# A change to a kernel

A Trainium2 kernel in raw Bass. Each change is traced through the code before it is run; then its result is given, and at the end why.

## The inputs

From the reference program:

~~~python
D_MODEL = 2048
BATCH = 1
SEQ = 256
DEPTH = 2
N_A_LAYERS = DEPTH // 2
N_B_LAYERS = DEPTH - N_A_LAYERS
S5_WIDTH = D_MODEL
S5_GROUP = 16
S5_GROUPS = S5_WIDTH // S5_GROUP
S5_STATE = 64
DT_MIN = 1e-3
DT_MAX = 1e-1
FOX_HEAD_DIM = 128
FOX_HEADS = D_MODEL // FOX_HEAD_DIM
FOX_WIDTH = FOX_HEADS * FOX_HEAD_DIM
Q_BLOCK = 128
RMS_EPS = 1e-6
NEG_INF = -1e30
F32 = jnp.float32
CHUNK = 64
EPS = 1e-6
NEG_INF_2 = -1e30
ROPE_BASE = 10000.0
RET_HEADS = 8
RET_DK = 128
RET_DV = 256
RET_QK_W = RET_HEADS * RET_DK
RET_V_W = RET_HEADS * RET_DV
MLA_HEADS = 16
MLA_Q_RANK = 512
MLA_KV_RANK = 512
MLA_NOPE = 128
MLA_ROPE = 64
MLA_DV = 128
MLA_V_W = MLA_HEADS * MLA_DV
N_BRANCH = 2
IN_SPLITS = (RET_QK_W, RET_QK_W, RET_V_W, RET_V_W, MLA_Q_RANK, MLA_KV_RANK, MLA_ROPE, MLA_V_W, N_BRANCH * D_MODEL)
D_IN = 2 * RET_QK_W + 2 * RET_V_W + MLA_Q_RANK + MLA_KV_RANK + MLA_ROPE + MLA_V_W + N_BRANCH * D_MODEL
_drawn_inputs = setup_inputs
def setup_inputs(seed=0):
    out = dict(first_inputs(seed))
    for name, value in second_inputs(seed + 1).items():
        if name != "x":
            out[name + "_2"] = value
    return out
def setup_inputs(seed=0):
    import zlib
    import numpy as np
    out = dict(_drawn_inputs(seed))
    spreads = {}
    factors = {'s5_a_re': 8.0,
     's5_b_glu': 8.0,
     'kv_norm': 3.648,
     'b_mod_2': 8.0,
     'g_norm_2': 8.0,
     'g_cq_2': 8.0,
     'g_ckv_2': 8.0,
     'w_uq_2': 5.787,
     'g_final_2': 2.82}
    for name, (base, spread) in spreads.items():
        noise = np.random.default_rng([zlib.crc32(name.encode()), seed]).standard_normal(out[name].shape)
        drawn = base * np.exp(spread * noise) if base else spread * noise
        out[name] = __import__('jax').numpy.asarray(drawn.astype(out[name].dtype))
    for name, factor in factors.items():
        out[name] = (out[name] * factor).astype(out[name].dtype)
    return out
~~~

## The kernel

This version passes the check below. Parts that the changes do not touch are left out, as marked.

~~~python
from contextlib import ExitStack
import math
import numpy as np
import concourse.bass as bass
from concourse import mybir
F32 = mybir.dt.float32
F32R = mybir.dt.float32r
I32 = mybir.dt.int32
ALU = mybir.AluOpType
ACT = mybir.ActivationFunctionType
AXX = mybir.AxisListType.X
P = 128
T = 256
D = 2048
KT = D // P
EPS = 1e-6
NEG = -1e30
GC, NS = 16, 64
PAIRS = D // GC // 2
CH = 4
NCH = T // CH
SG = 4
FOX_H, MLA_H, RET_H = 16, 16, 8
# ... lines 24 to 27 left out
BW = 2048
RAW, SPL = 4, 2
# ... lines 30 to 37 left out
def plan():
    jobs, b, t = {}, 0, 0
    for layer, names in ((None, FIRST_JOBS), (0, LAYER_JOBS), (1, LAYER_JOBS)):
        for name, nb in names:
            per = 1
# ... lines 43 to 54 stand in the diff
VECS = ["norm_pre0", "norm_pre1", "norm_post0", "norm_post1", "kv_norm", "s5_d", "b_glu", "g_final",
        "g_norm0", "g_norm1", "c"]
VEC_AT = {n: KT * i for i, n in enumerate(VECS)}
# ... lines 58 to 88 left out
def hybrid_program(nc, x_t, x_p, wstream, modstream, vecs, s5_adt, s5_b, s5_c, s5_cbd, s5_skip, fox_bf, positions,
                   eye, rope_inv, rope_swap, masks, decay, out):
    K = 1024
    BASE, TOP = 16512, 229344
    with ExitStack() as ctx:
        used = [BASE]
        def at(name, shape, dt, off):
            assert off + 4 * int(np.prod(shape[1:])) <= TOP, (name, off)
            return nc.alloc_sbuf_tensor_at(name, shape, dt, offset=off)
# ... lines 98 to 102 left out
        o_h, o_mod, o_stg, o_macc = take(16 * K), take(8 * K), take(8 * K), take(4 * K)
# ... lines 104 to 108 left out
        xs = at("xs", [P, KT, 2, T], F32R, o_xs)
        raw = [at(f"raw{i}", [P, BW], F32, o_raw + i * 8 * K) for i in range(RAW)]
        whi = [at(f"whi{i}", [P, BW], F32R, o_hi + i * 8 * K) for i in range(SPL)]
        wlo = [at(f"wlo{i}", [P, BW], F32R, o_lo + i * 8 * K) for i in range(SPL)]
        modw = [at(f"modw{i}", [P, MODW], F32, o_mod + i * 4 * K) for i in range(2)]
        modacc = at("modacc", [P, MODW], F32, o_macc)
        w1, w2, w3 = (at(f"w{i + 1}", [P, KT, T], F32, o_w[i]) for i in range(3))
        stg = at("stg", [P, 2, 4, T], F32, o_stg)
        ident = at("ident", [P, P], F32, take(512))
# ... lines 118 to 149 left out
        vtmp = [at(f"vtmp{i}", [P, PAIRS, GC], F32, o) for i, o in
                enumerate((o_w[2] + 4 * K, o_w[2] + 8 * K, o_w[2] + 12 * K, o_w[1] + 12 * K))]
        shift = at("shift", [P, NCH], F32, o_krope)
        ycs = [at(f"ycs{g}", [P, 4, CH, 4, 2, GC], F32, o) for g, o in
               enumerate((o_xs + 24 * K, o_xs + 16 * K, o_xs + 24 * K, o_macc))]
        mask = at("mask", [P, 2, 384], F32, o_cr + 12 * K)
        dmat = at("dmat", [P, RET_H, 384], F32, o_cr)
# ... lines 157 to 164 stand in the diff
        cks = at("cks", [P, 4, 2, T], F32R, o_h + 8 * K)
        qkv_b = at("qkv_b", [P, 12, T], F32, o_cr)
        ga_w = [at(f"ga_w{g}", [P, 4, T], F32, o) for g, o in enumerate((o_cr, o_cr + 4 * K, o_cr + 8 * K, o_stg))]
        stg_tiles = at("stg_tiles", [P, 8, T], F32, o_stg)
        zsig = at("zsig", [P, 4, T], F32, o_cr + 6 * K)
        angs = [at(f"angs{i}", [P, T], F32, o_stg + i * K) for i in range(4)]
        posi = at("posi", [P, T], I32, o_stg + 7 * K)
        acc = [ctx.enter_context(nc.psum_tensor(f"acc{i}", [P, 512], F32)) for i in range(2)]
        bank = [ctx.enter_context(nc.psum_tensor(f"bank{i}", [P, 512], F32)) for i in range(6)]
# ... lines 174 to 176 left out
        def sem(name):
            if name not in sems:
                sems[name] = ctx.enter_context(nc.semaphore(name))
            return sems[name]
# ... lines 181 to 205 left out
        def head_tile(g, t):
            if g % 2 == 0:
                return w1[:, t, :]
            return qkv_b[:, t, :] if t < 12 else w1[:, t + 2, :]
# ... lines 210 to 216 left out
        def blocks_of(eng, key, block, side=None, fresh=False):
            b0, _, nb, _ = JOBS[key]
# ... lines 219 to 224 left out
            first = fresh or key == (None, "u")
# ... lines 226 to 232 left out
            if final:
                for s in range(4):
                    block(nb - 4 + s, s)
        def tiles_of(key, j, s):
# ... lines 237 to 242 stand in the diff
            return 3 * RELEASES.index(key) + g + 1
        def before_last(side, early, last=KT - 1):
            def at_block(j):
                if side:
                    side(j)
                if j == last - 1:
                    early()
            return at_block
        def split_ahead(key, j):
            b0, _, nb, _ = JOBS[key]
# ... lines 253 to 262 stand in the diff
            return slice(PAIRS // SG * g, PAIRS // SG * (g + 1))
        def by_pair(first, ps, each):
            ap = s5c[:, first:first + 2, ps] if each else s5c[:, first:first + 1, ps]
# ... lines 266 to 282 left out
        def _(sp):
# ... lines 284 to 286 left out
            for dst, src in ((vec[:, :], vecs), (ident[:, :], eye), (swaps[:, :, :], rope_swap), (invf[:, :], rope_inv),
                             (bfv[:, :], fox_bf)):
                sp.dma_start(dst, src).then_inc(params_loaded, 16)
# ... lines 290 to 310 left out
        def _(pool):
# ... lines 312 to 326 left out
            def load(m, s):
                src = modstream[m] if isinstance(m, int) else modstream[bass.ds(m, 1), :, :].rearrange("a p n -> (a p) n")
                pool.dma_start(modw[s][:, :], src).then_inc(mod_loaded[s], 16)
# ... lines 330 to 338 left out
        def _(act):
            link = linked(act, "act_step")
            def split_hi(n, s):
                slot = s % RAW
                act.wait_ge(raw_loaded[slot], n * 4 + (16 - 4 * slot))
                act.activation(whi[s % SPL][:, :], raw[slot][:, :], ACT.Copy).then_inc(w_hi_done, 1)
            def hi_piece(n, of, q):
                if q == 0:
                    act.wait_ge(raw_loaded[n % RAW], 16 * (n // RAW + 1))
                c = slice(q * BW // of, (q + 1) * BW // of)
                ins = act.activation(whi[n % SPL][:, c], raw[n % RAW][:, c], ACT.Copy)
                ins.then_inc(w_hi_done if q == of - 1 else sem("w_hi_piece"), 1)
            def project(key, side=None, held=False):
# ... lines 352 to 361 stand in the diff
                        if positive(j, t - 1):
                            act.wait_ge(acc_summed, t - 1)
                        act.activation(acctmp[:, par % 2, :], acc[par % 2][:, T:2 * T], ACT.Copy).then_inc(acc_low_copied, 1)
                    if whole and split_ahead(key, j) and not (held and j == JOBS[key][2] - 1):
                        split_hi(j + (b0 + SPL), b0 + s + SPL)
                blocks_of(act, key, one, side)
            def z_copy(j, t):
# ... lines 369 to 372 left out
                act.activation(tile(w2, j), acc[t % 2][:, 0:T], ACT.Copy).then_inc(acc_summed, 1)
# ... lines 374 to 383 left out
            def squares(name, src, staging):
                for g in range(NSQUARES[name]):
                    if g >= 2:
                        act.wait_ge(sq_used, SQ_BEFORE[name] + g - 1)
                    act.activation(staging(g), src(g), ACT.Square).then_inc(sq_done, 1)
# ... lines 389 to 391 left out
            def split_x(name, src, dst, tiles, groups=None, key=None):
                if tiles:
                    act.wait_ge(acc_done, tiles)
                for g in groups or range(SPLIT_GROUPS[name]):
# ... lines 396 to 399 left out
                    act.activation(dst[:, 4 * g:4 * g + 4, 0, :], src(g), ACT.Copy).then_inc(x_hi_done, 1)
# ... lines 401 to 404 left out
            def attend_slot(a0, k, heads):
                if k + 1 < heads:
                    i, a = k + 1, a0 + k + 1
                    act.wait_ge(sem("att_max"), a + 1)
                    for n, (lo, hi) in enumerate(((0, 128), (128, 384))):
                        last = act.activation(smx[:, i % 2, lo:hi], smx[:, i % 2, lo:hi], ACT.Exp,
                                              bias=stat[:, i % 2, 2 + n:3 + n], accum_out=stat[:, i % 2, 4 + n:5 + n])
                    last.then_inc(sem("att_exp"), 1)
                if 0 <= k - 1 < heads:
                    i, a = k - 1, a0 + k - 1
# ... lines 415 to 422 stand in the diff
            act.activation(sm[2][:, :], sm[1][:, :], ACT.Exp).then_inc(sem("s5_mag"), 1)
            act.wait_ge(sem("s5_reduced"), 1)
# ... lines 425 to 431 left out
            for k in range(KT):
                last = act.activation(h[:, k, :], h[:, k, :], ACT.Copy, scale=vcol("norm_pre0")(k))
                if k % 4 == 3:
                    last.then_inc(sem("x_scaled"), 1)
# ... lines 436 to 453 left out
            def take_b(g, i):
                d, r = divmod(i, 2)
                act.wait_ge(sem("b_turned"), 8 * g + i + 1)
                src = bank[4 + i % 2][:, :].rearrange("p (k n) -> p k n", k=4)
                for m in range(2):
                    last = act.activation(bt[:, d, r, :, 64 * m:64 * m + 64], src[:, :, 64 * m:64 * m + 64], ACT.Copy,
                                          scale=half_mask(m))
                last.then_inc(sem("bt_ready"), 1)
            def take_k(g):
                act.wait_ge(sem("k_done"), 4 * (g + 1))
                src = bank[2][:, :].rearrange("p (d k c) -> p d k c", d=CH, k=4)
                for m in range(2):
                    c = slice(GC * m, GC * m + GC)
                    last = act.activation(kc[:, g, :, :, c], src[:, :, :, c], ACT.Copy, scale=half_mask(m))
                last.then_inc(sem("k_copied"), 1)
            def spread_k(g):
# ... lines 470 to 474 left out
                for j in range(4):
                    rows = slice(32 * j, 32 * j + 32)
                    last = act.activation(k128[rows, :, :, rows], kc[rows, g, :, :, :], ACT.Copy)
                last.then_inc(sem("k_spread"), 1)
# ... lines 479 to 509 left out
            def take_yc(g):
# ... lines 511 to 516 left out
                last.then_inc(sem("yc_first"), 1)
# ... lines 518 to 538 left out
            def glu_gate(g, tiles=range(4)):
                act.wait_ge(acc_summed, JOBS[(None, "glu")][1] + 4 * g + tiles[-1] + 1)
# ... lines 541 to 546 left out
            def glu_side(j):
                if j < 4:
                    if j >= 2:
                        act.wait_ge(sem("z_used"), j - 1)
                    act.activation(stg_half(j), group(w2)(j), ACT.Sigmoid).then_inc(sem("z_gate"), 1)
# ... lines 552 to 592 left out
            act.wait_ge(acc_summed, JOBS[(None, "foxz")][1])
            for g in range(4):
                act.activation(group(w3)(g), group(w3)(g), ACT.Copy, scale=FOX_SCALE).then_inc(sem("q_scaled"), 1)
            attend_slot(0, -1, FOX_H)
            def z_gate(g):
                act.wait_ge(acc_summed, JOBS[(None, "foxz")][1] + 4 * g + 4)
# ... lines 599 to 608 left out
            act.wait_ge(acc_done, JOBS[(None, "foxout")][1])
            for g in range(4):
                act.wait_ge(sem("silu_used"), g + 1)
                act.activation(xs[:, 4 * g:4 * g + 4, 0, :], group(w3)(g), ACT.Copy).then_inc(x_hi_done, 1)
            project((None, "foxout"), side=square_tile("post1", w1, acc_summed, JOBS[(None, "foxout")][1]))
            root("post1")
            for l in range(2):
# ... lines 616 to 622 left out
                    act.dma_start(dmat[:, :, :], decay).then_inc(sem("decay_loaded"), 16)
                else:
                    act.dma_start(dmat[:, :, :], decay).then_inc(sem("decay_loaded"), 16)
# ... lines 626 to 642 stand in the diff
                        act.wait_ge(sem("gn_centred"), 4 * l + g + 1)
                        act.activation(stg_half(0), group(w2)(g), ACT.Square).then_inc(sem("gn_squared"), 1)
                    if j % 4 == 1:
# ... lines 646 to 652 left out
                act.wait_ge(acc_summed, JOBS[(l, "rg")][1])
                project((l, "rg"), side=norm_side)
                def silu_side(j):
                    if j == 0:
                        act.wait_ge(acc_summed, JOBS[(l, "cq")][1])
# ... lines 658 to 662 left out
                def cq_side(j):
                    if j == 0:
                        act.wait_ge(sem("silu_used"), silu0 + 4)
                        act.dma_start(away["gated_retention"], w2[:, :, :]).then_inc(sem("gated_away"), 16)
# ... lines 667 to 674 left out
                def mg_side(j):
# ... lines 676 to 680 left out
                    if j % 4 == 3:
# ... lines 682 to 684 left out
                        act.wait_ge(acc_summed, JOBS[(l, "mg")][1] + 4 * g + 4)
                        act.activation(stg_half(g), group(w2)(g), ACT.Sigmoid).then_inc(sem("silu_gate"), 1)
# ... lines 687 to 696 left out
                act.wait_ge(acc_done, JOBS[(l, "gb3")][1])
# ... lines 698 to 727 left out
        def _(dve):
# ... lines 729 to 754 left out
            def project(key, dest, rows=P, side=None, turn=lambda ap: ap, held=False):
                b0, _, nb, _ = JOBS[key]
                mod = MOD_JOBS.index(key) if key in MOD_JOBS else None
                if mod is not None:
                    if mod:
                        dve.wait_ge(mod_reduced, 4 * mod)
                    dve.memset(modacc[:, :], 0.0).then_inc(mod_acc, 1)
                def one(j, s):
                    if mod is not None and not (held and j == nb - 1):
                        mod_step(mod, j, s)
                    piece, whole = pieces(key, j)
                    for t, par, jt, q in tiles_of(key, j, s):
                        if piece:
                            lo_piece(*piece, q)
                        if key == (None, "z"):
# ... lines 770 to 775 stand in the diff
                        split_lo(j + (b0 + SPL), b0 + s + SPL)
                blocks_of(dve, key, one, side or (None if key != (None, "s5out") else (lambda j: None)))
                if mod is not None:
                    dve.wait_ge(mod_reduced, 4 * (mod + 1))
                    l, c = divmod(mod, MOD_CHUNKS)
                    b = VEC_AT[f"b_mod{l}"] + 8 * c
                    dve.tensor_tensor(out=modv[l][:, 8 * c:8 * c + 8], in0=bank[5][:, 0:8], in1=vec[:, b:b + 8],
                                      op=ALU.add).then_inc(mod_added, 1)
                    dve.wait_ge(mod_added, mod + 1)
# ... lines 785 to 840 left out
            def rope(u, swapped, x, tmp, kind, n):
                dve.wait_ge(rope_swapped, u + 1)
                src = swapped.rearrange("p (a t) -> p a t", a=n)
                link(tt(tmp, src, bcast(trig[:, kind, 1, :], n), ALU.mult))
                link(tt(x, x, bcast(trig[:, kind, 0, :], n), ALU.mult))
                tt(x, x, tmp, ALU.add).then_inc(rope_done, 1)
# ... lines 847 to 1137 left out
            for l in range(2):
# ... lines 1139 to 1144 left out
                project((l, "rq"), lambda j: tile(w1, j))
                project((l, "rk"), lambda j: tile(w1, j + RET_H))
# ... lines 1147 to 1152 left out
                project((l, "rv"), lambda j: tile(w2, j), side=rope_side)
                def ret_side(j):
                    i = j // 2
                    if j % 2 == 0:
                        r = RET_H * l + i
                        if j == 0:
                            dve.wait_ge(sem("decay_loaded"), 16 * (l + 1))
                            dve.wait_ge(rope_done, ROPE_L * l + 8)
                        dve.wait_ge(sem("ret_scores"), r + 1)
                        if i >= 2:
                            dve.wait_ge(sem("ret_out"), r - 1)
                        tt(smx[:, i % 2, :], bank[i % 2][:, 0:384], dmat[:, i, :], ALU.mult).then_inc(sem("ret_decayed"), 1)
                        i -= 1
                    elif j < 15:
                        return
                    if i >= 0:
                        dve.wait_ge(sem("ret_out"), RET_H * l + i + 1)
                        dve.tensor_copy(w2[:, 2 * i:2 * i + 2, :], bank[4 + i % 2][:, :].rearrange("p (a t) -> p a t", a=2)
                                        ).then_inc(sem("ret_stored"), 1)
                project((l, "ga"), lambda j: tile(w3, j), side=ret_side)
                pair = lambda ap: ap.rearrange("p (a b) t -> p a b t", a=2)
                vst = stg[:, 1, 0:2, :]
                def norm_side(j):
                    g = j // 4
                    n = 4 * l + g + 1
                    if j % 4 == 0:
                        dve.wait_ge(sem("gn_mean"), n)
                        mean = bank[0][:, :].rearrange("p (a b t) -> p a b t", a=2, b=1).to_broadcast([P, 2, 2, T])
                        tt(pair(group(w2)(g)), pair(group(w2)(g)), mean, ALU.subtract).then_inc(sem("gn_centred"), 1)
# ... lines 1182 to 1185 left out
                    if j % 4 == 2:
# ... lines 1187 to 1189 left out
                        tt(pair(group(w2)(g)), pair(group(w2)(g)), vb, ALU.mult).then_inc(sem("gn_normed"), 1)
                project((l, "rg"), lambda j: tile(w1, j), side=norm_side)
                dve.wait_ge(sem("gn_normed"), 4 * l + 4)
                project((l, "cq"), lambda j: tile(cqr, j),
                        side=lambda j: silu_mul(silu0, j, group(w1)(j), stg_half(j), group(w2)(j)))
# ... lines 1195 to 1197 left out
                project((l, "ckv"), lambda j: tile(ckr, j), side=lambda j: latent("cq", cqr, cqs) if j == 2 else None)
                project((l, "kr"), lambda j: krope[:, :])
                def mg_side(j):
# ... lines 1201 to 1205 left out
                    if j % 4 == 3:
                        g = j // 4
                        dve.wait_ge(sem("silu_gate"), silu0 + 4 + g + 1)
                        tt(group(w2)(g), group(w2)(g), stg_half(g), ALU.mult).then_inc(sem("silu_used"), 1)
                dve.wait_ge(sem("gated_away"), 16 * (l + 1))
                project((l, "mg"), lambda j: tile(w2, j), side=mg_side)
                dve.wait_ge(sem("silu_used"), silu0 + 8)
                a0 = FOX_H + MLA_H * l
                def mla_slot(k):
                    attend_slot(a0, k, MLA_H, MLA_SCALE, 1, lambda i, o: tt(w2[:, i, :], w2[:, i, :], o, ALU.mult))
                for g in range(MLA_G):
                    project((l, f"uq{g}"), lambda j: head_tile(g, j))
                    def q_rope(j):
                        u = ROPE_L * l + 9 + 2 * g + j
                        dve.wait_ge(rope_done, u)
                        rope(u, bank[5][:, j * T:(j + 1) * T], head_tile(g, 4 + j).rearrange("p (a t) -> p a t", a=1),
                             rstd[:, :].rearrange("p (a t) -> p a t", a=1), 1, 1)
                    project((l, f"ukv{g}"), lambda j: head_tile(g, 6 + j), side=q_rope)
                    if g == 0:
                        dve.wait_ge(sem("ga_away"), 16 * (l + 1))
                    if g < MLA_G - 1:
                        project((l, f"gb{g}"), lambda j: w3[:, HG * g + j, :], side=lambda j: mla_slot(HG * g + j - 1))
# ... lines 1228 to 1247 left out
                dve.wait_ge(acc_summed, JOBS[(l, "mlaproj")][1])
                dve.wait_ge(x_lo_done, SPLIT_BEFORE[f"mlagated{l}"] + 4)
                def merge_side(j):
# ... lines 1251 to 1257 left out
                    if j >= 8:
                        t = 2 * (j - 8)
                        dve.wait_ge(acc_summed, JOBS[(l, "mlaproj")][1] + t + 2)
                        two = lambda b: b[:, t:t + 2, :]
# ... lines 1262 to 1279 left out
                def residual_side(j):
                    dve.wait_ge(acc_summed, JOBS[(l, "out")][1] + j + 1)
                    dve.scalar_tensor_tensor(out=h[:, j, :], in0=w2[:, j, :], scalar=mv[:, 2 * KT + j:2 * KT + j + 1],
                                             in1=h[:, j, :], op0=ALU.mult, op1=ALU.add).then_inc(sem("h_updated"), 1)
                project((l, "out"), lambda j: tile(w2, j), side=residual_side)
                dve.wait_ge(sem("h_updated"), KT * (l + 1))
            rms("final")
            for i in range(KT):
                last = dve.scalar_tensor_tensor(out=w1[:, i, :], in0=h[:, i, :], scalar=vcol("g_final")(i), in1=rstd[:, :],
                                                op0=ALU.mult, op1=ALU.mult)
# ... lines 1290 to 1301 stand in the diff
                            if fresh and isinstance(j, int) and j == 0 and q == 0 and k % 4 == 0:
                                pe.wait_ge(x_lo_done, SPLIT_BEFORE[fresh] + k // 4 + 1)
                            c = (q * kts + k) * cols
                            if key == (None, "z"):
                                for a in range(2):
                                    pe.matmul(acc[par % 2][:, 0:T], whi[w][:, c:c + cols], x_split[:, k, a, :],
                                              start=(k == 0 and a == 0), stop=False, skip_group_check=True)
                                mm = pe.matmul(acc[par % 2][:, 0:T], wlo[w][:, c:c + cols], x_split[:, k, 0, :],
                                               start=False, stop=(k == kts - 1), skip_group_check=True)
                                continue
                            pe.matmul(acc[par % 2][0:cols, :], whi[w][:, c:c + cols], x_split[:, k, :, :],
                                      start=(k == 0), stop=False, skip_group_check=True)
                            mm = pe.matmul(acc[par % 2][0:cols, 0:T], wlo[w][:, c:c + cols], x_split[:, k, 0, :],
                                           start=False, stop=(k == kts - 1), skip_group_check=True)
                            if key in RELEASES and j == JOBS[key][2] - 1 and k in (3, 7, 11):
                                mm.then_inc(sem("x_released"), 1)
                        mm.then_inc(acc_done, 1)
                blocks_of(pe, key, one, side, fresh)
                if key in MOD_JOBS:
                    mod = MOD_JOBS.index(key)
                    pe.wait_ge(mod_acc, (MOD_STEPS + 1) * (mod + 1))
                    if before_mod:
                        pe.wait_ge(*before_mod)
                    for j in range(MODW // P):
                        for q in range(4):
                            rows = slice(32 * q, 32 * q + 32)
                            mm = pe.matmul(bank[5][rows, j:j + 1], modacc[:, j * P + 32 * q:j * P + 32 * q + 32], ones_1[:, :],
                                           start=True, stop=True)
                            if j == MODW // P - 1:
                                mm.then_inc(mod_reduced, 1)
            def sum_tile(name, j):
                pe.wait_ge(sq_done, SQ_BEFORE[name] + j + 1)
                pe.matmul(bank[0][:, 0:T], part[:, :], stg_tiles[:, j % 8, :], start=(j == 0), stop=(j == KT - 1),
                          skip_group_check=True).then_inc(sq_used, 1)
            def sum_side(name):
                return lambda j: sum_tile(name, j - 1) if j else None
            def rms(name, staging):
                n = NSQUARES[name]
                for g in range(n):
                    pe.wait_ge(sq_done, SQ_BEFORE[name] + g + 1)
                    for k in range(4):
                        mm = pe.matmul(bank[0][:, 0:T], part[:, :], staging(g)[:, k, :],
                                       start=(g == 0 and k == 0), stop=(g == n - 1 and k == 3))
                    mm.then_inc(sq_used, 1)
            def rope(swapped, x, kind):
                pe.matmul(swapped, swaps[:, kind, :], x, start=True, stop=True).then_inc(rope_swapped, 1)
            def attend_slot(a0, k, heads, scores, value):
# ... lines 1349 to 1352 left out
                    scores(i, bank[i % 2]).then_inc(sem("att_scores"), 1)
                if 0 <= k - 1 < heads:
# ... lines 1355 to 1362 stand in the diff
                    mm.then_inc(sem("att_turned"), 1)
                if 0 <= k - 2 < heads:
                    i, a = k - 2, a0 + k - 2
                    pe.wait_ge(sem("att_copied"), a + 1)
# ... lines 1367 to 1374 stand in the diff
            for k in range(2):
                mm = pe.matmul(bank[0][:, 0:T], part[:, :], w1[:, k, :], start=(k == 0), stop=(k == 1))
            mm.then_inc(sq_used, 1)
            def turn_b(g, i):
                d, r = divmod(i, 2)
# ... lines 1380 to 1383 left out
                for k in range(4):
                    mm = pe.transpose(bank[4 + i % 2][:, k * P:(k + 1) * P],
                                      wgen[d % 2][:, r, 4 * k:4 * k + 4, :, :].rearrange("q p a c -> q (p a c)"), ident[:, :])
                mm.then_inc(sem("b_turned"), 1)
            def kernels(g, d):
# ... lines 1389 to 1395 left out
                for k in range(4):
                    for r in range(2):
                        for j in range(4):
                            at_k = (4 * d + k) * 2 * GC
                            mm = pe.matmul(bank[2][32 * j:32 * j + 32, at_k:at_k + 2 * GC],
                                           wgen[d % 2][:, r, 4 * k + j, :, :].rearrange("q a c -> q (a c)"),
                                           cbd[:, r, 4 * k + j, :], start=(r == 0), stop=(r == 1 and d > 0),
                                           skip_group_check=True)
                            if k == 3 and r == 1 and 0 < d:
                                mm.then_inc(sem("k_done") if d == CH - 1 else sem("k_half"), 1)
                    if d == 0:
                        for j in range(4):
                            mm = pe.matmul(bank[2][32 * j:32 * j + 32, at_k:at_k + 2 * GC], ident[:, 32 * j:32 * j + 32],
                                           skipd[:, 4 * g + k, :], start=False, stop=True, skip_group_check=True)
                            if k == 3:
                                mm.then_inc(sem("k_half"), 1)
            def ends(g):
                pe.wait_ge(acc_summed, 4 * g + 4)
                pe.wait_ge(sem("bt_ready"), 8 * (g + 1))
                pe.wait_ge(sem("k_copied"), g + 1)
                for k in range(4):
                    for r in range(2):
                        at_k = (2 * k + r) * NCH
                        for s in range(CH):
                            for j in range(4):
                                rows = slice(32 * j, 32 * j + 32)
                                mm = pe.matmul(bank[j][:, at_k:at_k + NCH], bt[rows, CH - 1 - s, r, k, :],
                                               w1[rows, 4 * g + k, s * NCH:(s + 1) * NCH], start=(s == 0), stop=(s == CH - 1))
                                if k == 3 and r == 1 and s == CH - 1:
                                    mm.then_inc(sem("e_done"), 1)
            def within(g):
                pe.wait_ge(sem("k_spread"), g + 1)
                pe.wait_ge(sem("y_copied"), 2 * g)
                for k in range(4):
# ... lines 1430 to 1433 left out
                    if k % 2:
                        mm.then_inc(sem("y_done"), 1)
# ... lines 1436 to 1454 left out
            def carried(g, k):
# ... lines 1456 to 1459 left out
                for j in range(4):
                    p = 16 * g + 4 * k + j
                    for r in range(2):
                        for m in range(2):
                            rows = slice(64 * m, 64 * m + 64)
                            mm = pe.matmul(dst[rows, :, j, :], state[rows, r, p, :], vall[rows, :, r, p, :],
                                           start=(r == 0), stop=(r == 1), skip_group_check=True)
                            if k == 3 and j == 3 and r == 1:
                                mm.then_inc(sem("yc_done"), 1)
            def turn_y(g, k):
# ... lines 1470 to 1474 left out
                for i in range(CH):
                    at_s = t * T + step_in_slot[i] * NCH
                    mm = pe.matmul(bank[4 + b][:, at_s:at_s + NCH],
                                   ycs[g][:, k, i, :, :, :].rearrange("q j m c -> q (j m c)"), shift[:, :],
                                   start=True, stop=True, skip_group_check=True)
                if t == 1:
                    mm.then_inc(sem("y_turned"), 1)
# ... lines 1482 to 1494 left out
            project((None, "s5out"), xs, fresh="s5gated", side=sum_side("post0"))
            sum_tile("post0", KT - 1)
# ... lines 1497 to 1503 stand in the diff
            pe.wait_ge(sem("cum_ready"), 1)
            def fox_scores(i, b):
                sel = ident[:, i:i + 1]
                for n, (lo, m) in enumerate(((0, P), (P, T))):
# ... lines 1508 to 1510 left out
                    mm = pe.matmul(o, sel.to_broadcast([P, P]), fcum[:, 4, 0:m], start=False, stop=True)
                return mm
            pe.wait_ge(mod_added, MOD_JOBS.index((None, "q")) + 1)
# ... lines 1514 to 1520 left out
            for l in range(2):
# ... lines 1522 to 1526 left out
                def rope_side(j):
                    if j % 2:
                        u = j // 2
                        if u == 0:
                            pe.wait_ge(acc_summed, JOBS[(l, "rv")][1])
                        if u >= 4:
                            pe.wait_ge(rope_done, ROPE_L * l + u - 3)
                        rope(bank[u % 4][:, :], w1[:, 2 * u:2 * u + 2, :], 0)
                project((l, "rv"), xs, side=rope_side)
                def ret_score(i):
                    r = RET_H * l + i
                    if i >= 2:
                        pe.wait_ge(sem("ret_decayed"), r - 1)
# ... lines 1540 to 1563 stand in the diff
                    if j == 0:
                        pe.wait_ge(rope_done, ROPE_L * l + 8)
                        pe.wait_ge(acc_summed, JOBS[(l, "ga")][1])
                        pe.wait_ge(mod_added, MOD_JOBS.index((l, "rv")) + 1)
                    if j % 2 == 0:
                        ret_score(j // 2)
                        if j:
                            ret_result(j // 2 - 1)
                    if j == 15:
                        ret_result(RET_H - 1)
                project((l, "ga"), xs, side=ret_side, before_mod=(sem("ret_stored"), RET_H * (l + 1)))
                def norm_side(j):
                    g = j // 4
                    if j % 4 == 0:
                        pe.wait_ge(sem("ret_stored"), RET_H * (l + 1))
                        src, b, done = group(w2)(g), bank[0], sem("gn_mean")
                    elif j % 4 == 1:
                        pe.wait_ge(sem("gn_squared"), 4 * l + g + 1)
                        src, b, done = stg_half(0), bank[1], sem("gn_var")
                    else:
                        return
                    for a in range(2):
                        for e in range(2):
                            mm = pe.matmul(b[:, a * T:(a + 1) * T], part[:, :], src[:, 2 * a + e, :],
                                           start=(e == 0), stop=(e == 1))
                    mm.then_inc(done, 1)
# ... lines 1590 to 1593 left out
                def mg_side(j):
                    if j == 1:
                        rms(f"ckv{l}", lambda g: stg_half(0))
                    if j == 2:
                        pe.wait_ge(acc_summed, JOBS[(l, "mg")][1])
                        rope(bank[4][:, 0:T], krope[:, :], 1)
                project((l, "mg"), xs, side=mg_side)
                a0 = FOX_H + MLA_H * l
# ... lines 1602 to 1608 stand in the diff
                        o = b[:, lo:lo + w]
                        pe.matmul(o, head_tile(g, m)[:, n * P:(n + 1) * P], head_tile(g, 6 + m)[:, 0:w], start=True, stop=False)
                        mm = pe.matmul(o, head_tile(g, 4 + m // 2)[half, n * P:(n + 1) * P], krope[half, 0:w], start=False, stop=True)
                    return mm
                mla_slot = lambda k: attend_slot(a0, k, MLA_H, mla_scores, lambda i: head_tile(i // HG, 10 + i % HG))
                for g in range(MLA_G):
                    project((l, f"uq{g}"), cqs, fresh=f"cq{l}" if g == 0 else None, kts=4)
                    def q_rope(j):
                        if j == 0:
                            pe.wait_ge(acc_summed, JOBS[(l, f"uq{g}")][1] + 6)
                            if g:
                                pe.wait_ge(sem("att_stored"), a0 + HG * g - 4)
                            else:
                                pe.wait_ge(mod_added, MOD_JOBS.index((l, "mg")) + 1)
                        rope(bank[5][:, j * T:(j + 1) * T], head_tile(g, 4 + j), 1)
                    project((l, f"ukv{g}"), cks, fresh=f"ckv{l}" if g == 0 else None, kts=4, side=q_rope)
                    project((l, f"gb{g}"), xs, side=lambda j: mla_slot(HG * g + j - 1))
                def slot_side(j):
                    if j < 3:
                        mla_slot(MLA_H - 1 + j)
                project((l, "retproj"), xs, fresh=f"retgated{l}", side=slot_side, before_mod=(sem("att_stored"), a0 + MLA_H))
# ... lines 1630 to 1669 left out
def blocks(w):
    k, n = w.shape
    t = w.reshape(k // P, P, n // P, P).transpose(2, 1, 0, 3).reshape(n // P, P, k)
    if k == D:
        return t
# ... lines 1675 to 1680 stand in the diff
    return np.concatenate([t, np.zeros((1, P, BW - KT * n), t.dtype)], axis=2)
def lay_out(x, norm_pre, norm_post, s5_w_in, s5_a_re, s5_a_im, s5_log_dt, s5_b_re, s5_b_im, s5_c_re, s5_c_im, s5_d,
            s5_w_glu, s5_b_glu, s5_w_out, kv_norm, kv_w, kv_b_f, fox_w_in, fox_w_out, c_2, positions_2, w_mod_2,
# ... lines 1684 to 1705 left out
    a["s5_cbd"] = np.ascontiguousarray(cbd.reshape(P, 2, SG, PAIRS // SG, 2 * GC).transpose(2, 0, 1, 3, 4))
    dd = np.zeros((P, KT, 2 * GC), np.float32)
    for q in range(2 * GC):
        dd[q::2 * GC, :, q] = col(s5_d[0])[q::2 * GC]
    a["s5_skip"] = dd
# ... lines 1711 to 1729 stand in the diff
    assert len(a["wstream"]) == NBLOCKS
    a["modstream"] = np.concatenate([w_mod_2[l].reshape(KT, P, MOD_CHUNKS, MODW).transpose(2, 0, 1, 3).reshape(-1, P, MODW)
                                     for l in range(2)])
# ... lines 1733 to 1745 left out
~~~

## The check

Each version is built for the chip and then run in the instruction-level simulator with its race detector on. The run must end, and the outputs must be finite and agree with the reference within bounds. A version can fail by a data race, a semaphore race, a deadlock, NaN or inf, wrong values, a read of memory that it has not written, or a refusal by the build. The simulator fills memory that was never written with NaN and refuses most reads of bytes that still belong to an earlier tile.

## Change 1, to the kernel above

~~~diff
--- before.py
+++ after.py
@@ -43,12 +43,15 @@
             if name[:2] == "uq":
                 per = [4, 2]
             elif name[:3] == "ukv":
-                per = [4, 4]
-            tiles = nb if per == 1 else sum(per)
+                per = [4, 2]
+            elif name in ("v", "rv"):
+                per = "values"
+            tiles = nb if per == 1 else nb // 2 if per == "values" else sum(per)
             jobs[(layer, name)] = (b, t, nb, per)
             b, t = b + nb, t + tiles
     return jobs, b
 JOBS, NBLOCKS = plan()
+VALUE_JOBS = [(None, "v"), (0, "rv"), (1, "rv")]
 GLU_BLOCK = JOBS[(None, "glu")][0]
 MOD_JOBS = [(None, n) for n in ("glu", "s5out", "k", "v", "q")] + \
            [(0, n) for n in ("rv", "ga", "mg", "retproj", "mlaproj")] + [(1, "rv"), (1, "mg")]
@@ -157,8 +160,6 @@
         fcum = at("fcum", [P, 5, T], F32, o_cr)
         smx = at("smx", [P, 2, 384], F32, o_stg)
         ptx = at("ptx", [P, 2, 384], F32, o_stg + 3 * K)
-        vtx = at("vtx", [P, 2, T], F32, o_stg + 6 * K)
-        rvt = at("rvt", [P, 2, 2, T], F32, o_stg + 3 * K)
         cqr = at("cqr", [P, 4, T], F32, o_cr)
         ckr = at("ckr", [P, 4, T], F32, o_cr + 4 * K)
         cqs = at("cqs", [P, 4, 2, T], F32R, o_h)
@@ -237,6 +238,9 @@
             b0, t0, nb, per = JOBS[key]
             if per == 1:
                 return [(j + t0, s + t0, j, 0)]
+            if per == "values":
+                o, k = divmod(j, 4)
+                return [(t0 + 2 * o + q, t0 + 2 * o + q, 2 * o + q, q) for q in range(2)] if k == 3 else []
             before = sum(per[:s])
             return [(t0 + before + q, t0 + before + q, before + q, q) for q in range(per[s])]
         def released(key, g):
@@ -253,10 +257,25 @@
             return not isinstance(j, int) or b0 + j + SPL < NBLOCKS
         def pieces(key, j):
             b0, _, nb, per = JOBS[key]
-            if per == 1:
+            if per == 1 or per == "values":
                 return None, True
             first, last = key[1][:2] == "uq" and j == 0, key[1][:3] == "ukv" and j == nb - 1
             return (None if first else (b0 + j - 1 + SPL, per[j])), last
+        def is_value(key, jt):
+            return key in VALUE_JOBS or (key[1][:3] == "ukv" and jt >= 4)
+        def values_read(key, j):
+            return 12 * VALUE_JOBS.index(key) + 3 * (j // 4) + j % 4 + 1
+        def value_half(key, jt, src, h):
+            o, q = divmod(jt, 2)
+            src = src[:, h * T:(h + 1) * T]
+            if key[1] == "rv":
+                return w2[:, 2 * (2 * o + h) + q, :], src
+            tokens, two = slice(q * P, (q + 1) * P), src.rearrange("p (a d) -> p a d", a=2)
+            if key[1] == "v":
+                return w2[:, 4 * o + 2 * h:4 * o + 2 * h + 2, tokens], two
+            if int(key[1][3:]) % 2 == 0:
+                return w1[:, 10 + 2 * h:12 + 2 * h, tokens], two
+            return (qkv_b[:, 10:12, tokens], w1[:, 14:16, tokens])[h], two
         def positive(j, n):
             return not isinstance(n, int) or n > 0
         def group_pairs(g):
@@ -352,10 +371,16 @@
                 b0 = JOBS[key][0]
                 def one(j, s):
                     piece, whole = pieces(key, j)
-                    for t, par, _, q in tiles_of(key, j, s):
+                    if key in VALUE_JOBS and j % 4 < 3:
+                        act.wait_ge(sem("values_read"), values_read(key, j))
+                    for t, par, jt, q in tiles_of(key, j, s):
                         if piece:
                             hi_piece(*piece, q)
                         act.wait_ge(acc_done, t + 1)
+                        if is_value(key, jt):
+                            to, half = value_half(key, jt, acc[par % 2], 1)
+                            act.activation(to, half, ACT.Copy).then_inc(acc_low_copied, 1)
+                            continue
                         if key == (None, "z"):
                             z_copy(j, t)
                             continue
@@ -415,8 +440,7 @@
                     act.wait_ge(sem("att_turned"), a + 1)
                     if a >= 2:
                         act.wait_ge(sem("att_out"), a - 1)
-                    act.activation(ptx[:, i % 2, :], bank[2][:, 0:384], ACT.Copy)
-                    act.activation(vtx[:, i % 2, :], bank[3][:, 0:256], ACT.Copy).then_inc(sem("att_copied"), 1)
+                    act.activation(ptx[:, i % 2, :], bank[2][:, 0:384], ACT.Copy).then_inc(sem("att_copied"), 1)
             act.wait_ge(sem("adt_loaded"), 16)
             act.activation(sm[0][:, :], adt[:, 2, :], ACT.Exp).then_inc(sem("s5_dt"), 1)
             act.wait_ge(sem("s5_angle"), 1)
@@ -626,17 +650,10 @@
                 root(f"pre_l{l}")
                 split_x(f"pre_l{l}", stg_half, xs, JOBS[(l, "rq")][1])
                 act.dma_start(away["residual"], h[:, :, :]).then_inc(sem("residual_away"), 16)
-                for n in ("rq", "rk", "rv"):
+                for n in ("rq", "rk"):
                     project((l, n))
-                def ret_side(j):
-                    if j % 2 == 0:
-                        i, r = j // 2, l * RET_H + j // 2
-                        act.wait_ge(sem("ret_turned"), r + 1)
-                        if i >= 2:
-                            act.wait_ge(sem("ret_out"), r - 1)
-                        act.activation(rvt[:, i % 2, :, :], bank[2 + i % 2][:, :].rearrange("p (a e) -> p a e", a=2), ACT.Copy
-                                       ).then_inc(sem("ret_values"), 1)
-                project((l, "ga"), side=ret_side)
+                project((l, "rv"), side=lambda j: None)
+                project((l, "ga"))
                 def norm_side(j):
                     g = j // 4
                     if j % 4 == 0:
@@ -770,6 +787,10 @@
                             dve.wait_ge(acc_done, t + 1)
                             continue
                         dve.wait_ge(acc_low_copied, t + (1 if key == (None, "u") else 1 - 16))
+                        if is_value(key, jt):
+                            to, half = value_half(key, jt, acc[par % 2], 0)
+                            dve.tensor_copy(to, half).then_inc(acc_summed, 1)
+                            continue
                         dve.tensor_tensor(out=dest(jt), in0=turn(acc[par % 2][0:rows, 0:T]), in1=turn(acctmp[0:rows, par % 2, :]),
                                           op=ALU.add).then_inc(acc_summed, 1)
                     if whole and split_ahead(key, j) and not (held and j == JOBS[key][2] - 1):
@@ -1290,12 +1311,35 @@
             last.then_inc(sem("result_ready"), 1)
         @block.tensor
         def _(pe):
+            def values(t, q, w, x_split, k0, first, last):
+                if first:
+                    pe.wait_ge(acc_summed, t - 1)
+                tokens = slice(q * P, (q + 1) * P)
+                for k in range(4):
+                    c = slice(4 * P * k, 4 * P * (k + 1))
+                    for part_w, a in ((whi[w], 0), (wlo[w], 0), (whi[w], 1)):
+                        mm = pe.matmul(acc[t % 2][:, :], x_split[:, k0 + k, a, tokens], part_w[:, c],
+                                       start=(first and k == 0 and part_w is whi[w] and a == 0),
+                                       stop=(last and k == 3 and a == 1), skip_group_check=True)
+                return mm
             def project(key, x_split, fresh=None, cols=P, kts=KT, side=None, before_mod=None):
                 b0 = JOBS[key][0]
                 def one(j, s):
                     pe.wait_ge(w_lo_done, j + (b0 + 1))
                     w = (b0 + s) % SPL
-                    for t, par, _, q in tiles_of(key, j, s):
+                    if key in VALUE_JOBS:
+                        o, k4 = divmod(j, 4)
+                        for q in range(2):
+                            mm = values(JOBS[key][1] + 2 * o + q, q, w, x_split, 4 * k4, k4 == 0, k4 == 3)
+                            if k4 == 3:
+                                mm.then_inc(acc_done, 1)
+                        if k4 < 3:
+                            mm.then_inc(sem("values_read"), 1)
+                        return
+                    for t, par, jt, q in tiles_of(key, j, s):
+                        if is_value(key, jt):
+                            values(t, q, w, x_split, 0, True, True).then_inc(acc_done, 1)
+                            continue
                         if positive(j, t - 1):
                             pe.wait_ge(acc_summed, t - 1)
                         for k in range(kts):
@@ -1355,8 +1399,6 @@
                     i, a = k - 1, a0 + k - 1
                     if a:
                         pe.wait_ge(sem("att_copied"), a)
-                    for m in range(2):
-                        pe.transpose(bank[3][:, m * P:(m + 1) * P], value(i)[:, m * P:(m + 1) * P], ident[:, :])
                     pe.wait_ge(sem("att_probs"), a + 1)
                     for m in range(3):
                         mm = pe.transpose(bank[2][:, m * P:(m + 1) * P], smx[:, i % 2, m * P:(m + 1) * P], ident[:, :])
@@ -1367,8 +1409,9 @@
                     if a >= 2:
                         pe.wait_ge(sem("att_stored"), a - 1)
                     o = bank[4 + i % 2]
-                    pe.matmul(o[:, 0:T], vtx[:, i % 2, 0:P], ptx[:, i % 2, 0:T], start=True, stop=False, skip_group_check=True)
-                    pe.matmul(o[:, P:T], vtx[:, i % 2, P:T], ptx[:, i % 2, T:384], start=False, stop=True,
+                    v = value(i)
+                    pe.matmul(o[:, 0:T], v[:, 0:P], ptx[:, i % 2, 0:T], start=True, stop=False, skip_group_check=True)
+                    pe.matmul(o[:, P:T], v[:, P:T], ptx[:, i % 2, T:384], start=False, stop=True,
                               skip_group_check=True).then_inc(sem("att_out"), 1)
             pe.wait_ge(sem("ones_set"), 2)
             pe.wait_ge(sq_done, 1)
@@ -1497,7 +1540,7 @@
             pe.wait_ge(ms_ready, NORM_NO["post0"] + 1)
             rms("mid", stg_half)
             project((None, "k"), xs, fresh="kv")
-            project((None, "v"), xs)
+            project((None, "v"), xs, side=lambda j: None)
             project((None, "f"), xs, cols=FOX_H)
             project((None, "q"), xs, fresh="pre1")
             pe.wait_ge(sem("q_scaled"), 4)
@@ -1540,24 +1583,16 @@
                     q, k, b = w1[:, i, :], w1[:, RET_H + i, :], bank[i % 2]
                     pe.matmul(b[:, 0:T], k[:, 0:P], q, start=True, stop=True)
                     pe.matmul(b[:, T:384], k[:, P:T], q[:, P:T], start=True, stop=True).then_inc(sem("ret_scores"), 1)
-                    if i >= 2:
-                        pe.wait_ge(sem("ret_values"), r - 1)
-                    for m in range(2):
-                        for e in range(2):
-                            mm = pe.transpose(bank[2 + i % 2][:, m * T + e * P:m * T + (e + 1) * P],
-                                              w2[:, 2 * i + e, m * P:(m + 1) * P], ident[:, :])
-                    mm.then_inc(sem("ret_turned"), 1)
                 def ret_result(i):
                     r = RET_H * l + i
                     pe.wait_ge(sem("ret_decayed"), r + 1)
-                    pe.wait_ge(sem("ret_values"), r + 1)
                     if i >= 2:
                         pe.wait_ge(sem("ret_stored"), r - 1)
                     for e in range(2):
                         o = bank[4 + i % 2]
-                        pe.matmul(o[:, e * T:(e + 1) * T], rvt[:, i % 2, 0, e * P:(e + 1) * P], smx[:, i % 2, 0:T],
+                        pe.matmul(o[:, e * T:(e + 1) * T], w2[:, 2 * i, e * P:(e + 1) * P], smx[:, i % 2, 0:T],
                                   start=True, stop=False, skip_group_check=True)
-                        mm = pe.matmul(o[:, e * T + P:(e + 1) * T], rvt[:, i % 2, 1, e * P:(e + 1) * P], smx[:, i % 2, T:384],
+                        mm = pe.matmul(o[:, e * T + P:(e + 1) * T], w2[:, 2 * i + 1, e * P:(e + 1) * P], smx[:, i % 2, T:384],
                                        start=False, stop=True, skip_group_check=True)
                     mm.then_inc(sem("ret_out"), 1)
                 def ret_side(j):
@@ -1602,7 +1637,7 @@
                 def mla_scores(i, b):
                     g, m = divmod(i, HG)
                     if m == 0:
-                        pe.wait_ge(acc_summed, JOBS[(l, f"ukv{g}")][1] + 8)
+                        pe.wait_ge(acc_summed, JOBS[(l, f"ukv{g}")][1] + 6)
                         pe.wait_ge(rope_done, ROPE_L * l + 11 + 2 * g)
                     half = slice(64 * (m % 2), 64 * (m % 2) + 64)
                     for n, (lo, w) in enumerate(((0, P), (P, T))):
@@ -1675,6 +1710,9 @@
     per = D // k
     t = np.concatenate([t, np.zeros((-len(t) % per, P, k), t.dtype)])
     return t.reshape(-1, per, P, k).transpose(0, 2, 1, 3).reshape(-1, P, D)
+def value_blocks(w):
+    kq, no = w.shape[0] // (4 * P), w.shape[1] // (4 * P)
+    return w.reshape(kq, 4, P, no, 4 * P).transpose(3, 0, 2, 1, 4).reshape(no * kq, P, BW)
 def narrow(w):
     n = w.shape[1]
     t = w.reshape(KT, P, n).transpose(1, 0, 2).reshape(1, P, KT * n)
@@ -1711,19 +1749,21 @@
     a["fox_bf"] = np.ascontiguousarray(kv_b_f.reshape(FOX_H, 1))
     a["positions"] = np.ascontiguousarray(np.broadcast_to(positions_2, (P, T)))
     w = kv_w
-    stream = [blocks(s5_w_in[0]), blocks(s5_w_glu[0]), blocks(s5_w_out[0]), blocks(w[:, 0:D]), blocks(w[:, D:2 * D]),
+    stream = [blocks(s5_w_in[0]), blocks(s5_w_glu[0]), blocks(s5_w_out[0]), blocks(w[:, 0:D]), value_blocks(w[:, D:2 * D]),
               narrow(w[:, 2 * D:]), blocks(fox_w_in[0]), blocks(fox_w_out[0])]
     for l in range(2):
         w = w_in_2[l]
         cut = np.cumsum([0, 1024, 1024, 2048, 2048, 512, 512, 64, 2048, 2048, 2048])
         rq, rk, rv, rg, cq, ckv, kr, mg, ga, gb = (w[:, cut[i]:cut[i + 1]] for i in range(10))
-        stream += [blocks(m) for m in (rq, rk, rv, ga, rg, cq, ckv, np.concatenate([kr, kr], axis=1), mg)]
+        stream += [blocks(rq), blocks(rk), value_blocks(rv)]
+        stream += [blocks(m) for m in (ga, rg, cq, ckv, np.concatenate([kr, kr], axis=1), mg)]
         uq = w_uq_2[l].reshape(512, MLA_H, 192)
         ukv = w_ukv_2[l].reshape(512, MLA_H, 256)
         for g in range(MLA_G):
             hs = slice(HG * g, HG * g + HG)
             stream.append(blocks(np.concatenate([uq[:, hs, 0:128].reshape(512, -1), uq[:, hs, 128:].reshape(512, -1)], axis=1)))
-            stream.append(blocks(np.concatenate([ukv[:, hs, 0:128].reshape(512, -1), ukv[:, hs, 128:].reshape(512, -1)], axis=1)))
+            stream.append(blocks(ukv[:, hs, 0:128].reshape(512, -1)))
+            stream.append(value_blocks(ukv[:, hs, 128:].reshape(512, -1)))
             stream.append(blocks(gb[:, HG * P * g:HG * P * (g + 1)]))
         stream += [blocks(w_ret_proj_2[l]), blocks(w_mla_proj_2[l]), blocks(w_out_2[l])]
     a["wstream"] = np.concatenate(stream)
~~~

### Trace

1. The hunks in order.
- `plan`: `ukv` becomes `per = [4, 2]`. `v` and `rv` become `"values"`, with `nb // 2` = 8 tiles. `VALUE_JOBS` is new.
- SBUF views: `vtx` and `rvt` go.
- `tiles_of`, `pieces`: a value job yields two tiles at `j % 4 == 3`, and none otherwise.
- `is_value`, `values_read`, `value_half`: new; they touch w1, w2 and `qkv_b`.
- ACT `project`: waits on `values_read`, copies half 1 of `acc`.
- ACT `attend_slot`: no copy from `bank[3]`; `att_copied` moves to the `ptx` copy.
- ACT retention: `ret_side` goes; `rv` gets an empty side.
- DVE `project`: copies half 0 of `acc`.
- PE: `values`, with x stationary and the weights moving; attention and retention read the values directly; `bank[3]` is unused in attention; `ret_turned` and `ret_values` go; the `v` job gets an empty side.
- `mla_scores`: +8 becomes +6.
- Host: `value_blocks` for `v`, `rv` and the value part of `ukv`.

2. Host layout. `reshape(kq, 4, P, no, 4*P).transpose(3, 0, 2, 1, 4)` with a 2048x2048 w gives kq = no = 4, 16 blocks, block j = 4·o + kq. PE takes `o, k4 = divmod(j, 4)`, x row 4·k4 + k and columns 512k to 512k+512. These agree. For `ukv` the 512x512 value part gives one block. The nope part has four 512-row tiles, packed four to a block, so it is one block too. nb stays 2, tiles 4 + 2 = 6, and block counts are unchanged.

3. Matmul operands. `x_split[:, k0 + k, a, tokens]` is [128,128] F32R and `part_w[:, c]` is [128,512] F32R. The output is 512 fp32, one 2 KiB bank, which is the limit in the Trainium skill's PSUM page. The products are hi·hi, lo_w·hi_x and hi_w·lo_x, the same three as before. `start` is true only for k = 0, `whi`, a = 0 of the first block; `stop` falls on the last. The q = 0 and q = 1 groups stay open together but lie in `acc[t % 2]` for consecutive t, hence in different banks. `first_mm` clears only its own bank.

4. Weight slot reuse. Can ACT overwrite `whi` before PE has read it? At j = 0, 1, 2 of `v`, ACT waits for 1, 2, 3. PE increments `values_read` after q = 1 of each of those blocks. At j = 3 ACT waits for both tiles' `acc_done`. At j = 4 the wait is 4, at j = 14 it is 12. `rv` of layer 0 starts at 13. The counts match, and matmuls complete in program order. DVE has no such wait at j % 4 < 3. The low part needs the high part of the same block, which ACT writes only after its wait. The body of `split_lo` is left out, so that link rests on its data need.

5. `acc` handshake, with o = 1, tiles t0+2 and t0+3. PE waits `acc_summed` ≥ t−1, so tile t−2 in the same bank is summed. ACT waits `acc_done` t+1, copies columns 256 to 511 and increments `acc_low_copied`. DVE waits `acc_low_copied` ≥ t − 15 (16 z tiles never increment it), copies columns 0 to 255 and increments `acc_summed`. ACT and DVE therefore never read one bank together. `acctmp` is not written by value tiles; the next normal tile still waits `acc_summed` t−1.

6. Deadlock in `rv`. PE block 4o now needs tile 2o−1, which DVE sums at its block 4o−1. Does DVE wait there for a rope that PE issues later? PE issues rope u at j = 2u+1, so u = 2o−1 at side 4o−1, before block 4o. PE's `rope_done` wait trails by four ropes. DVE's `rope_side` is left out; with a matching j there is no cycle. Its weight splits for j+2 are issued at block j, ahead of PE's need.

7. Value layouts. `v`: `w2[:, 4*o + 2*h : ..., tokens]` takes columns a·128, so head = 4o + 2h + a, with tokens q in columns qP. Attention reads `v[:, 0:P]` against `ptx[:, .., 0:T]` and `v[:, P:T]` against T:384, as `vtx` was read. `rv`: head 2o+h at tile 2i+q, all 256 columns; `ret_result` reads `w2[:, 2*i, ...]` and `w2[:, 2*i + 1, ...]`. `ukv` even: w1 10 to 13, as `head_tile(g, 10..13)`. Odd: `qkv_b` 10, 11 and w1 14, 15, again `head_tile`. All agree.

8. Readiness. Retention waits `acc_summed` ≥ `JOBS[(l, "ga")][1]` at j = 0, so every `rv` tile is stored, ACT halves included through `acc_low_copied`. MLA waits `ukv` start + 6, all six tiles. DVE overwrites `w2[:, 2i:2i+2]` only after `ret_out` r+1, incremented by PE's last read of head i. The removed `ret_values` waits guarded `rvt` and banks 2 and 3, which retention no longer uses. `smx` is still guarded by `ret_out` r−1.

9. Lifetime of values in attention. They are now read at slot i+2, where the transpose read them at slot i+1. MLA group 0's head 3 is read at slot 5, in `gb1` at j = 2, before `uq2`. ACT's write for `ukv2` follows `acc_done` of a later PE tile, so w1 10 to 13 are free. Group 1 frees `qkv_b` and w1 14, 15 in `gb2`, before `ukv3`. Heads 13, 14 and 15 are read in `retproj` at j = 0, 1, 2. Who next writes `qkv_b[:, 11]` (the `ga_w[2]` bytes) is left out, so the wait on that reload cannot be checked. For fox, the printed lines do not show where `foxz` goes; its destination is left out.

10. `att_copied`. One ACT instruction now copies `bank[2]` and increments. PE waits `att_copied` ≥ a before rewriting `bank[2]`, and a+1 before the output matmul. ACT's `att_out` wait protects `ptx`. Nothing hangs on `bank[3]`.

11. Pieces. For `ukv` j = 1, `hi_piece(b0+2, of=2, q)` covers 1024 columns twice, in the slot of block b0, already consumed. `w_hi_piece` now rises by 1 there instead of 3. `lo_piece` is left out; `uq` already uses of = 2, so its count cannot be one fixed 3 per block, but the formula is not shown.

12. Loops. `values_read(key, j)` and `divmod(j, 4)` need a Python j, and a side appears to select unrolling. PE `v`, ACT `rv`, PE `rv` and DVE `rv` all have sides. The ACT and DVE calls for `v` are left out. ACT `ga` without a side uses only per = 1 code.

13. `x_released` is incremented only in the non-value path. `v` is followed by `f` on the same x, and `rv` by `ga`, so neither is the last reader of its x. The `RELEASES` list itself is left out.

14. Weighing. Every printed count, layout and bank order closes. The riskiest new access is ACT rewriting `whi` between partial value blocks; `act.wait_ge(sem("values_read"), values_read(key, j))` closes it. What remains is in unseen lines: the `w_hi_piece` count (a hang), the late `qkv_b` read (a race) and unrolling of `v` (a build refusal). None follows from the printed code, so a pass is forecast.

Verdict before the run: it passes the check (chance of passing: 69 in 100).

### Result

The version failed with a data race.

~~~text
PsumBankConflict: PSUM bank conflict (core 0): PE WRITE(bank5) and the earlier DVE READ(bank5) both use PSUM bank 7, partitions 0-31, and nothing orders them: the earlier instruction is DVE instruction #1407 and engine PE is only synchronized with DVE instructions through #1406.
Prior Instruction I-7208 : DVE TensorTensor wait:S[rope_swapped]>=10 out=[dt.float32@rstd_77_set:[[256, 128], [1, 256]]] in=[dt.float32@bank5_set:[[512, 128], [1, 256]], dt.float32@trig_70_set+768:[[1024, 128], [1, 256]]] op=AluOpType.mult  update:S[dve_step]++1
Current Instruction I-19688 :  PE Matmult out=[dt.float32@bank5_set+256:[[512, 128], [1, 256]]] in=[dt.float32@w1_62_set+1280:[[4096, 128], [1, 256]], dt.float32@swaps_69_set+128:[[256, 128], [1, 128]]] start_tensor_calc=True stop_tensor_calc=True tile_size=(128, 128) tile_position=(0, 0)  update:S[rope_swapped]++1
~~~

## Trying a fix

The conflict is inside `q_rope` at l = 0, g = 0. DVE #1407 waits `rope_swapped` >= 10 and reads the first half of `bank5` (j = 0); PE writes the second half from w1 tile 5 (offset 1280, j = 1). PE's `q_rope` has no wait at j = 1. With `per = [4, 4]`, PE's last `ukv` tile, t0+7, waited `acc_summed` >= t0+6, which counts tiles t0+4 and t0+5, summed after DVE's j = 0 side. `per = [4, 2]` ends at t0+5, whose wait, t0+4, counts only block 0, summed before that side. PE must wait for rope u = ROPE_L*l + 9 + 2g, whose final add raises `rope_done` to u+1. Waiting in `q_rope` serves every g and l. The printed `rv` ropes and retention scores have explicit bank waits.

~~~diff
--- before.py
+++ after.py
@@ -1656,4 +1656,6 @@
                             else:
                                 pe.wait_ge(mod_added, MOD_JOBS.index((l, "mg")) + 1)
+                        else:
+                            pe.wait_ge(rope_done, ROPE_L * l + 10 + 2 * g)
                         rope(bank[5][:, j * T:(j + 1) * T], head_tile(g, 4 + j), 1)
                     project((l, f"ukv{g}"), cks, fresh=f"ckv{l}" if g == 0 else None, kts=4, side=q_rope)
~~~

The new count, 10 + 2g plus the layer base, is one below the 11 + 2g that `mla_scores` waits for, so it names the j = 0 rope and orders its bank read before the write. That DVE rope needs only PE's earlier j = 0 swap, so no cycle appears. Later risks remain: the unseen `w_hi_piece` count may hang, and the reload over `qkv_b` may race with the value read moved to slot 15. A pass is more likely than not. Chance of passing: 72 in 100.

The patched version passed the check.

The run confirms the added wait and that no count, hang or value fault lay behind it; the patched version was not run on a chip. It cures the fault and keeps the whole change. It waits for the rope's final add, although only the rope's first instruction reads `bank[5]`; the version before the change also kept PE's second swap behind DVE's first rope. The forecast's "needs only PE's earlier j = 0 swap" is incomplete: `dve.wait_ge(rope_done, u)` stands there too, counting DVE's own earlier ropes, so no cycle arises.

## Why change 1 failed

The Trainium skill's PSUM page gives the rule: two engines that access one bank and quadrant at the same time collide even at disjoint columns, with error 1004 and mostly wrong reads. The two halves of `bank[5]` are one bank.

Before the change no wait was written for this pair; the number of tiles in block 1 protected it. A chip is exposed, though PE's 12 matmuls between its last `acc_summed` wait and the second swap make an overlap unlikely; not run.

The trace in hindsight. No step visited MLA's `q_rope`. Step 8 recounted `ukv` start + 6 only for readiness of the tiles. Step 5 checked `acc_summed` only as the guard of `acc` and `acctmp`. Neither asked what else PE's per-tile `acc_summed` waits had ordered when the job had eight tiles.

The printed code showed it: all three waits in PE's `q_rope` stand under `if j == 0`, and `values` waits only for t−1.

Step 14's "Every printed count, layout and bank order closes" is therefore false. Its three remaining worries, the `w_hi_piece` count, the late `qkv_b` read and the unrolling of `v`, lie in lines that the patched version leaves as they were, and that version passed the check.

To carry over. When a change lowers the number of tiles in a job, recompute the largest value its per-tile wait reaches, and check each access, in that job's sides or after the job, that relied on that wait and has none of its own. Compare PSUM accesses by two different engines by bank and quadrant, not by column.
